# A change to a kernel

A Trainium2 kernel in Tile for eight cores. Each change is traced through the code before it is run; then its result is given, and at the end why.

## The inputs

From the reference program:

~~~python
D_MODEL = 1024
BATCH = 1
SEQ = 1024
DEPTH = 2
N_MIXERS = 2
EXPAND = 2
D_INNER = EXPAND * D_MODEL
CONF_KERNEL = 31
HEADDIM = 64
SSD_HEADS = D_INNER // HEADDIM
SSD_GROUPS = 4
D_STATE = 128
SSD_CONV = 5
CHUNK = 128
SSD_CONV_DIM = D_INNER + 2 * SSD_GROUPS * D_STATE
SSD_IN = D_INNER + SSD_CONV_DIM + 2 * SSD_HEADS
N_CONF_LAYERS = (DEPTH + 1) // 2
N_SSD_LAYERS = DEPTH // 2
EPS = 1e-5
kernel_name = "bidir_conformer_ssd_hybrid"
_drawn_inputs = setup_float32
def setup_float32(seed: int = 0) -> dict:
    key = jax.random.key(0)
    ks = jax.random.split(key, 20)
    f32 = jnp.float32
    NC, NS = N_CONF_LAYERS, N_SSD_LAYERS
    x = jax.random.normal(ks[0], (BATCH, SEQ, D_MODEL), f32)
    norm_w = 1.0 + 0.02 * jax.random.normal(ks[1], (DEPTH, D_MODEL), f32)
    final_norm_w = 1.0 + 0.02 * jax.random.normal(ks[2], (D_MODEL,), f32)
    cm_w_in = jax.random.normal(ks[3], (NC, D_MODEL, 3 * D_INNER), f32) * D_MODEL ** -0.5
    cm_dw_w = jax.random.normal(ks[4], (NC, CONF_KERNEL, D_INNER), f32) * CONF_KERNEL ** -0.5
    cm_dw_b = 0.02 * jax.random.normal(ks[5], (NC, D_INNER), f32)
    cm_ln_w = 1.0 + 0.02 * jax.random.normal(ks[6], (NC, D_INNER), f32)
    cm_ln_b = 0.02 * jax.random.normal(ks[7], (NC, D_INNER), f32)
    cm_w_out = jax.random.normal(ks[8], (NC, D_INNER, D_MODEL), f32) * D_INNER ** -0.5
    ssd_w_in = jax.random.normal(ks[9], (NS, D_MODEL, SSD_IN), f32) * D_MODEL ** -0.5
    ssd_conv_w = jax.random.normal(ks[10], (NS, SSD_CONV, SSD_CONV_DIM), f32) * SSD_CONV ** -0.5
    ssd_conv_b = 0.02 * jax.random.normal(ks[11], (NS, SSD_CONV_DIM), f32)
    u = jax.random.uniform(ks[12], (NS, 2, SSD_HEADS), f32)
    dt0 = jnp.exp(u * (math.log(0.1) - math.log(0.001)) + math.log(0.001))
    ssd_dt_bias = dt0 + jnp.log(-jnp.expm1(-dt0))
    ssd_A_log = jnp.log(jax.random.uniform(ks[13], (NS, 2, SSD_HEADS), f32, 1.0, 16.0))
    ssd_D = 1.0 + 0.1 * jax.random.normal(ks[14], (NS, SSD_HEADS), f32)
    ssd_norm_w = 1.0 + 0.02 * jax.random.normal(ks[15], (NS, D_INNER), f32)
    ssd_w_out = jax.random.normal(ks[16], (NS, D_INNER, D_MODEL), f32) * D_INNER ** -0.5
    return {"x": x, "norm_w": norm_w, "final_norm_w": final_norm_w,
            "cm_w_in": cm_w_in, "cm_dw_w": cm_dw_w, "cm_dw_b": cm_dw_b,
            "cm_ln_w": cm_ln_w, "cm_ln_b": cm_ln_b, "cm_w_out": cm_w_out,
            "ssd_w_in": ssd_w_in, "ssd_conv_w": ssd_conv_w, "ssd_conv_b": ssd_conv_b,
            "ssd_dt_bias": ssd_dt_bias, "ssd_A_log": ssd_A_log, "ssd_D": ssd_D,
            "ssd_norm_w": ssd_norm_w, "ssd_w_out": ssd_w_out}
def setup_float32(seed=0):
    import zlib
    import numpy as np
    out = dict(_drawn_inputs(seed))
    spreads = {}
    factors = {'final_norm_w': 2.783,
     'cm_dw_b': 3.303,
     'cm_ln_w': 5.369,
     'cm_ln_b': 6.457,
     'ssd_conv_b': 2.683,
     'ssd_norm_w': 3.952}
    for name, (base, spread) in spreads.items():
        noise = np.random.default_rng([zlib.crc32(name.encode()), seed]).standard_normal(out[name].shape)
        drawn = base * np.exp(spread * noise) if base else spread * noise
        out[name] = __import__('jax').numpy.asarray(drawn.astype(out[name].dtype))
    for name, factor in factors.items():
        out[name] = (out[name] * factor).astype(out[name].dtype)
    return out
def setup_inputs():
    return {k: jnp.asarray(v).astype(jnp.bfloat16) for k, v in setup_float32(0).items()}
~~~

## The kernel

This version passes the check below. Parts that the changes do not touch are left out, as marked.

~~~python
from contextlib import ExitStack
import concourse.bass as bass
from concourse import mybir
BF = mybir.dt.bfloat16
F32 = mybir.dt.float32
ACT = mybir.ActivationFunctionType
ALU = mybir.AluOpType
ENG = mybir.EngineType
G = [list(range(8))]
EPS = 1e-5
def input_shard_spec():
    return {}
def kernel(tc, ins, outs):
    nc = tc.nc
    x = ins["x"][0]
    out = outs[0][0]
    sdma = nc.sync.dma_start
    gdma = nc.gpsimd.dma_start
    with (
        tc.sbuf_pool(name="const", bufs=1) as cp,
        tc.sbuf_pool(name="big", bufs=1) as bp,
        tc.sbuf_pool(name="work", bufs=2) as wp,
        tc.psum_pool(name="psum", bufs=1) as pp,
        tc.tile_pool(name="dram", bufs=1, space=bass.MemoryType.DRAM) as dp,
        ExitStack() as order,
    ):
        def k4(name, shape):
            return bp.tile(shape, BF, name=name, tag="k4", bufs=8)
        def k2(name, shape):
            return bp.tile(shape, BF, name=name, tag="k2", bufs=8)
        def k8(name, shape):
            return bp.tile(shape, BF, name=name, tag="k8", bufs=4)
        def ps_mm(name="mm"):
            return pp.tile([128, 512], F32, name=name, tag="mm", bufs=4)
        def ps_acc(name="acc"):
            return pp.tile([128, 512], F32, name=name, tag="acc", bufs=2)
        def ps_tp(name="tp"):
            return pp.tile([128, 1024], BF, name=name, tag="tp", bufs=2)
        man = {ENG.SP, ENG.PE, ENG.Activation, ENG.Pool}
        order.enter_context(tc.manual_schedule(engines=man | {ENG.DVE}))
        xt = [k4(f"xt{i}", [128, 2, 1024]) for i in range(4)]
        for i in range(2):
            sdma(out=xt[i][:], in_=x[i * 256:(i + 1) * 256, :].rearrange("(a p) d -> p a d", p=128))
# ... lines 44 to 47 left out
        wv = [k4(f"w1_{j}", [128, 8, 256]) for j in range(3)]
# ... lines 49 to 53 left out
        dww = cp.tile([32, 256], BF, name="dww")
        nc.vector.memset(dww[:], 0.0)
        sdma(out=dww[0:31, :], in_=ins["cm_dw_w"][0][:, bass.ds(pid * 256, 256)])
        vec = cp.tile([38, 128], BF, name="vec")
# ... lines 58 to 66 left out
        sdma(out=vec[31:36, :], in_=cw[:, bass.ds(grp * 128 + odd * 512 + 2048, 128)])
        sdma(out=vec[36:38, :], in_=rows(cbias[bass.ds(pid * 256, 256)]))
        rowb = cp.tile([128, 5, 4], BF, name="rowb")
        sdma(out=rowb[:, 0:2, :], in_=ins["ssd_dt_bias"][0][:, bass.ds(pid * 4, 4)].partition_broadcast(128))
        sdma(out=rowb[:, 2:4, :], in_=ins["ssd_A_log"][0][:, bass.ds(pid * 4, 4)].partition_broadcast(128))
        sdma(out=rowb[:, 4, :], in_=ins["ssd_D"][0, bass.ds(pid * 4, 4)].partition_broadcast(128))
        lnr = k4("lnr", [128, 2048])
        onesf = cp.tile([128, 128], F32, name="onesf")
        nc.gpsimd.memset(onesf[:], 1.0)
        identf = cp.tile([128, 128], F32, name="identf")
        nc.gpsimd.affine_select(out=identf[:], in_=onesf[:], compare_op=ALU.is_equal, fill=0.0, base=0,
                                pattern=[[-1, 128]], channel_multiplier=1)
        ident = cp.tile([128, 128], BF, name="ident")
        nc.vector.tensor_copy(out=ident[:], in_=identf[:])
        mhalf = cp.tile([128, 8], F32, name="mhalf")
        nc.gpsimd.memset(mhalf[:], -0.5)
        vecn = cp.tile([16, 128], BF, name="vecn")
        gdma(out=vecn[:], in_=ins["norm_w"].rearrange("l (k p) -> (l k) p", p=128))
        onemean = cp.tile([128, 1], BF, name="onemean")
        nc.vector.memset(onemean[:], 1.0 / 2048)
        onesb = cp.tile([128, 128], BF, name="onesb")
        nc.vector.memset(onesb[:], 1.0)
        hid = cp.tile([128, 32], BF, name="hid")
# ... lines 90 to 93 left out
        ss = cp.tile([128, 8], F32, name="ss")
        rs = cp.tile([128, 8], F32, name="rs")
        dgx = k2("dgx", [128, 8, 128])
        hnT = [k8(f"hnT{h}", [128, 8, 512]) for h in range(2)]
        def sq_x(i):
            nc.scalar.activation(out=junk[:], in_=xt[i][:, 0, :], func=ACT.Square, accum_out=ss[:, 2 * i:2 * i + 1])
            nc.vector.scalar_tensor_tensor(out=h1[:], in0=xt[i][:, 1, :], scalar=1.0, in1=xt[i][:, 1, :], op0=ALU.mult, op1=ALU.mult,
                                           accum_out=ss[:, 2 * i + 1:2 * i + 2])
        def fin_x(i):
            sl = slice(2 * i, 2 * i + 2)
            nc.vector.tensor_scalar(out=rs[:, sl], in0=ss[:, sl], scalar1=1.0 / 1024, scalar2=EPS, op0=ALU.mult, op1=ALU.add)
            nc.gpsimd.tensor_tensor(out=rs[:, sl], in0=rs[:, sl], in1=mhalf[:, 0:2], op=ALU.pow)
        def dg_x(i):
            for t in (2 * i, 2 * i + 1):
                nc.vector.tensor_scalar(out=dgx[:, t, :], in0=ident[:], scalar1=rs[:, t:t + 1], scalar2=None, op0=ALU.mult)
        junk = wp.tile([128, 1024], BF, name="junk", tag="junk", bufs=1)
        h1 = bp.tile([128, 1024], F32, name="h1")
        def xpose(half):
            for k in range(8):
                ps = ps_mm("tx")
                for t in range(4):
                    i = 4 * half + t
                    nc.tensor.matmul(ps[:, t * 128:(t + 1) * 128], lhsT=xt[i // 2][:, i % 2, k * 128:(k + 1) * 128],
                                     rhs=dgx[:, i, :], start=True, stop=True)
                if k % 2 == 0:
                    nc.vector.tensor_scalar(out=hnT[half][:, k, :], in0=ps[:], scalar1=vn[:, k:k + 1], scalar2=None, op0=ALU.mult)
                else:
                    nc.scalar.activation(out=hnT[half][:, k, :], in_=ps[:], func=ACT.Copy, scale=vn[:, k:k + 1])
        def proj(w, cb, half):
            ps = ps_mm()
            for k in range(8):
                nc.tensor.matmul(ps[:], lhsT=w[:, k, cb * 128:(cb + 1) * 128], rhs=hnT[half][:, k, :], start=(k == 0), stop=(k == 7))
            return ps
        upad = []
        for cb in range(2):
# ... lines 129 to 132 left out
        def glu(cb, half, between=None):
            pv = proj(wv[0], cb, half)
            if between:
                between()
            pg = proj(wv[1], cb, half)
            th = wp.tile([128, 512], BF, name="th", tag="th")
            nc.scalar.activation(out=th[:], in_=pg[:], func=ACT.Tanh, scale=0.5)
            nc.vector.scalar_tensor_tensor(out=upad[cb][:, 15 + half * 512:15 + half * 512 + 512], in0=th[:], scalar=1.0,
                                           in1=pv[:], op0=ALU.add, op1=ALU.mult)
# ... lines 142 to 149 left out
        vn = cp.tile([128, 16], F32, name="vn")
# ... lines 151 to 158 left out
        trile = cp.tile([128, 128], F32, name="trile")
        nc.gpsimd.affine_select(out=trile[:], in_=onesf[:], compare_op=ALU.is_ge, fill=0.0, base=0,
                                pattern=[[1, 128]], channel_multiplier=-1)
        trige = cp.tile([128, 128], F32, name="trige")
        nc.gpsimd.affine_select(out=trige[:], in_=onesf[:], compare_op=ALU.is_ge, fill=0.0, base=0,
                                pattern=[[-1, 128]], channel_multiplier=1)
        NEG = -1.0e30
        negm = cp.tile([128, 2, 128], BF, name="negm")
        nc.vector.tensor_scalar(out=negm[:, 0, :], in0=trile[:], scalar1=1.0, scalar2=-NEG, op0=ALU.subtract, op1=ALU.mult)
        nc.vector.tensor_scalar(out=negm[:, 1, :], in0=trige[:], scalar1=1.0, scalar2=-NEG, op0=ALU.subtract, op1=ALU.mult)
        glu(0, 0)
        glu(1, 0, between=lambda: xpose(1))
        cst = cp.tile([16, 512], BF, name="cst")
        fzd = dp.tile([2, 33280], BF, name="fzd")
        gxd = dp.tile([8, 16, 128], BF, name="gxd")
        tsel = cp.tile([16, 2, 4], F32, name="tsel")
        for q in range(2):
            nc.gpsimd.affine_select(out=tsel[:, q, :], in_=onesf[0:16, 0:4], compare_op=ALU.is_equal, fill=0.0, base=-(8 + 4 * q),
                                    pattern=[[-1, 4]], channel_multiplier=1)
        nc.gpsimd.tensor_tensor(out=tsel[:, 0, :], in0=tsel[:, 0, :], in1=tsel[:, 1, :], op=ALU.add)
        nc.gpsimd.tensor_copy(out=cst[:].rearrange("p (a b) -> p a b", a=4), in_=tsel[:, 0, :].unsqueeze(2).broadcast_to([16, 4, 128]))
        zt = wp.tile([128, 520], BF, name="zt", tag="zt", bufs=1)
        nc.gpsimd.memset(zt[:], 0.0)
        gdma(out=fzd[:].rearrange("q (p f) -> (q p) f", p=64), in_=zt[:])
        vps = ps_tp("vps")
        nc.tensor.transpose(vps[:, 0:38], vec[:], ident[0:38, 0:38])
        vc = cp.tile([128, 38], F32, name="vc")
        nc.vector.tensor_copy(out=vc[:], in_=vps[:, 0:38])
        snw = vc[:, 16:18]
        dps = ps_tp("dps")
        for cb in range(2):
            nc.tensor.transpose(dps[:, cb * 32:(cb + 1) * 32], dww[:, cb * 128:(cb + 1) * 128], ident[0:32, 0:32])
        dwT = cp.tile([128, 2, 32], BF, name="dwT")
        nc.vector.tensor_copy(out=dwT[:], in_=dps[:, 0:64].rearrange("p (a b) -> p a b", a=2))
        dwst = cp.tile([128, 2, 4, 8], BF, name="dwst")
        for cb in range(2):
            for q in range(4):
                for cg in range(4):
                    nc.gpsimd.tensor_copy(out=dwst[32 * q:32 * q + 32, cb, cg, :], in_=dwT[32 * cg:32 * cg + 32, cb, 8 * q:8 * q + 8])
        wd = bp.tile([128, 2, 32, 32], BF, name="wd", tag="k5", bufs=1)
        for cb in range(2):
            nc.gpsimd.tensor_tensor(
                out=wd[:, cb],
                in0=dwst[:, cb].rearrange("p g i -> p (g i)").unsqueeze(2).broadcast_to([128, 32, 32]),
                in1=hid[:].unsqueeze(1).broadcast_to([128, 32, 32]), op=ALU.mult)
        wo1 = bp.tile([128, 16, 1024], BF, name="wo1", tag="k32", bufs=1)
        wo1src = ins["cm_w_out"][0].rearrange("(k p) n -> p k n", p=128)
        usts = []
        def shift(cb):
            ust = k8(f"ust{cb}", [128, 4, 1032])
            ud = dp.tile([128, 1056], BF, name=f"ud{cb}")
            sdma(out=ud[:], in_=upad[cb][:])
            for q in range(4):
                sdma(out=ust[32 * q:32 * q + 32, :, :], in_=ud[:, 8 * q:8 * q + 1032].rearrange("(g c) t -> c g t", c=32))
            usts.append(ust)
        glu(0, 1)
        xown = bp.tile([128, 1024], BF, name="xown")
        sdma(out=xown[:], in_=x[bass.ds(pid * 128, 128), :])
        sdma(out=lnr[0:1, :], in_=ins["cm_ln_w"][:, :])
        sdma(out=lnr[1:2, :], in_=ins["cm_ln_b"][:, :])
        for c in range(4):
            sdma(out=wo1[:, 4 * c:4 * c + 4, :], in_=wo1src[:, 4 * c:4 * c + 4, :])
        shift(0)
        glu(1, 1)
        shift(1)
        win2 = ins["ssd_w_in"][0].rearrange("(k p) n -> p k n", p=128)
        wbc = bp.tile([128, 8, 128], BF, name="wbc")
        sdma(out=wbc[:], in_=win2[:, :, bass.ds(grp * 128 + odd * 512 + 4096, 128)])
        wx = bp.tile([128, 8, 256], BF, name="wx")
        sdma(out=wx[:], in_=win2[:, :, bass.ds(pid * 256 + 2048, 256)])
        wzd = bp.tile([128, 8, 264], BF, name="wzd")
        sdma(out=wzd[:, :, 0:256], in_=win2[:, :, bass.ds(pid * 256, 256)])
        for d in range(2):
            sdma(out=wzd[:, :, 256 + 4 * d:260 + 4 * d], in_=win2[:, :, bass.ds(pid * 4 + (5120 + 32 * d), 4)])
        order.close()
        order.enter_context(tc.manual_schedule(engines=man))
        zs = k4("zs", [128, 8, 2, 128])
        zr = k4("zr", [128, 8, 2, 128])
        dgw = k4("dgw", [128, 16, 128])
        for i in range(16):
            nc.vector.tensor_scalar(out=dgw[:, i, :], in0=ident[:], scalar1=vc[:, i:i + 1], scalar2=None, op0=ALU.mult)
        us = [k2(f"us{cb}", [128, 8, 128]) for cb in range(2)]
        ur = [k2(f"ur{cb}", [128, 8, 128]) for cb in range(2)]
        for cb in range(2):
            for half in range(2):
                pz = proj(wv[2], cb, half)
                nc.scalar.activation(out=zs[:, half * 4:half * 4 + 4, cb, :],
                                     in_=pz[:].rearrange("p (s t) -> p s t", s=4), func=ACT.Silu)
        for cb in range(2):
            for half in range(2):
                ps = ps_acc("cv")
                for i in range(8):
                    for cg in range(4):
                        nc.tensor.matmul(ps[32 * cg:32 * cg + 32, :], lhsT=wd[:, cb, cg * 8 + i, :],
                                         rhs=usts[cb][:, cg, half * 512 + i:half * 512 + i + 512],
                                         start=(i == 0), stop=(i == 7), tile_position=(0, 32 * cg))
                nc.scalar.activation(out=us[cb][:, half * 4:half * 4 + 4, :], in_=ps[:].rearrange("p (s t) -> p s t", s=4),
                                     func=ACT.Identity, bias=vc[:, 18 + cb:19 + cb])
        with tc.collective(replica_groups=G, shared_outs=[zr[:], ur[0][:], ur[1][:]], sems=3) as cc:
            n0 = cc.remote_dma_broadcast_einops(zr[:], zs[:], remote_sem=cc.sems[0], rearrange="R p S c t -> S p R c t")
            n1 = cc.remote_dma_broadcast_einops(ur[0][:], us[0][:], remote_sem=cc.sems[1], rearrange="R p S t -> S p R t")
            n2 = cc.remote_dma_broadcast_einops(ur[1][:], us[1][:], remote_sem=cc.sems[2], rearrange="R p S t -> S p R t")
            cc.wait_inc(cc.sems[0], n0, acquire=[zr[:]])
            cc.wait_inc(cc.sems[1], n1, acquire=[ur[0][:]])
            cc.wait_inc(cc.sems[2], n2, acquire=[ur[1][:]])
        wo2 = bp.tile([128, 16, 1024], BF, name="wo2")
        nc.vector.tensor_copy(out=wo2[:, :, 0:1], in_=ur[1][:, 0, 0:16].unsqueeze(2))
        wo2src = ins["ssd_w_out"][0].rearrange("(k p) n -> p k n", p=128)
        for c in range(4):
            sdma(out=wo2[:, 4 * c:4 * c + 4, :], in_=wo2src[:, 4 * c:4 * c + 4, :])
        fnw = bp.tile([128, 1024], BF, name="fnw")
        sdma(out=fnw[:], in_=ins["final_norm_w"][:].partition_broadcast(128))
        st = ps_mm("st")
        usq = [k2(f"usq{cb}", [128, 8, 128]) for cb in range(2)]
        for cb in range(2):
            nc.vector.tensor_tensor(out=usq[cb][:], in0=ur[cb][:], in1=ur[cb][:], op=ALU.mult)
        for cb in range(2):
            for j in range(8):
                nc.tensor.matmul(st[:, 0:1], lhsT=ur[cb][:, j, :], rhs=onemean[:], start=(cb == 0 and j == 0), stop=(cb == 1 and j == 7))
        st2 = ps_mm("st2")
        for cb in range(2):
            for j in range(8):
                nc.tensor.matmul(st2[:, 0:1], lhsT=usq[cb][:, j, :], rhs=onemean[:], start=(cb == 0 and j == 0), stop=(cb == 1 and j == 7))
        lst = cp.tile([128, 4], F32, name="lst")
        nc.vector.tensor_copy(out=lst[:, 0:1], in_=st[:, 0:1])
        nc.vector.tensor_tensor(out=lst[:, 2:3], in0=lst[:, 0:1], in1=lst[:, 0:1], op=ALU.mult)
        nc.vector.tensor_tensor(out=lst[:, 2:3], in0=st2[:, 0:1], in1=lst[:, 2:3], op=ALU.subtract)
        nc.vector.tensor_scalar(out=lst[:, 2:3], in0=lst[:, 2:3], scalar1=0.0, scalar2=EPS, op0=ALU.max, op1=ALU.add)
        nc.gpsimd.tensor_tensor(out=lst[:, 3:4], in0=lst[:, 2:3], in1=mhalf[:, 0:1], op=ALU.pow)
        dgl = cp.tile([128, 128], BF, name="dgl")
        nc.vector.tensor_scalar(out=dgl[:], in0=ident[:], scalar1=lst[:, 3:4], scalar2=None, op0=ALU.mult)
        mrc = cp.tile([128, 2], BF, name="mrc")
        nc.vector.memset(mrc[:, 1:2], 1.0)
        nc.vector.scalar_tensor_tensor(out=mrc[:, 0:1], in0=lst[:, 0:1], scalar=-1.0, in1=lst[:, 3:4], op0=ALU.mult, op1=ALU.mult)
        sb2 = ps_mm("sb2")
        nc.tensor.matmul(sb2[:, 0:128], lhsT=onesb[:], rhs=dgl[:], start=True, stop=True)
        rstd = cp.tile([128, 128], BF, name="rstd")
        nc.vector.tensor_copy(out=rstd[:], in_=sb2[:, 0:128])
        mrp = ps_tp("mrp")
        nc.tensor.transpose(mrp[0:2, 0:128], mrc[:], ident[:])
        mrow = cp.tile([2, 128], BF, name="mrow")
        nc.scalar.activation(out=mrow[:], in_=mrp[0:2, 0:128], func=ACT.Copy)
        gT = k4("gT", [128, 2, 8, 128])
        po = [ps_acc(f"po{n}") for n in range(2)]
        def ln_mm(cb, q):
            sl = slice(4 * q, 4 * q + 4)
            yt = wp.tile([128, 4, 128], BF, name="yt", tag="yt")
            nc.vector.tensor_tensor(out=yt[:], in0=ur[cb][:, sl, :], in1=rstd[:].unsqueeze(1).broadcast_to([128, 4, 128]), op=ALU.mult)
            ps = ps_mm("ln")
            for j in range(4):
                s = 2 * (4 * q + j) + cb
                reg = ps[:, j * 128:(j + 1) * 128]
                nc.tensor.matmul(reg, lhsT=dgw[:, s, :], rhs=yt[:, j, :], start=True, stop=False)
                nc.tensor.matmul(reg, lhsT=lnr[0:2, s * 128:(s + 1) * 128], rhs=mrow[:], start=False, stop=True)
            sg = wp.tile([128, 4, 128], BF, name="sg", tag="sg")
            nc.scalar.activation(out=sg[:], in_=ps[:].rearrange("p (a b) -> p a b", a=4), func=ACT.Silu)
            nc.vector.tensor_tensor(out=gT[:, cb, sl, :], in0=sg[:], in1=zr[:, sl, cb, :], op=ALU.mult)
        for cb in range(2):
            for q in range(2):
                ln_mm(cb, q)
        def wo_mm(n, i):
            cb, r = i // 8, i % 8
            nc.tensor.matmul(po[n][:], lhsT=gT[:, cb, r, :], rhs=wo1[:, 2 * r + cb, n * 512:(n + 1) * 512], start=(i == 0), stop=(i == 15))
        h1b = k2("h1b", [128, 1024])
        hs = [k2(f"hs{n}", [128, 4, 128]) for n in range(2)]
        sq = cp.tile([128, 2], F32, name="sq")
        def h1_out(n):
            ns = slice(n * 512, (n + 1) * 512)
            nc.vector.tensor_tensor(out=h1b[:, ns], in0=po[n][:], in1=xown[:, ns], op=ALU.add)
            nc.vector.tensor_tensor(out=h1[:, ns], in0=po[n][:], in1=xown[:, ns], op=ALU.add)
            nc.scalar.activation(out=junk[:, 0:512], in_=h1[:, ns], func=ACT.Square, accum_out=sq[:, n:n + 1])
        def h1_t(n):
            tp = ps_tp("tph")
            for k in range(4):
                nc.tensor.transpose(tp[:, k * 128:(k + 1) * 128], h1b[:, (4 * n + k) * 128:(4 * n + k + 1) * 128], ident[:])
            nc.vector.tensor_tensor(out=hs[n][:], in0=tp[:, 0:512].rearrange("p (k t) -> p k t", k=4),
                                    in1=vn[:, 8 + 4 * n:12 + 4 * n].unsqueeze(2).broadcast_to([128, 4, 128]), op=ALU.mult)
# ... lines 336 to 345 left out
        rsm = cp.tile([128, 1], F32, name="rsm")
# ... lines 347 to 349 left out
        rsall = cp.tile([128, 8, 1], F32, name="rsall")
        rs1 = cp.tile([128, 1], F32, name="rs1")
        with tc.collective(replica_groups=G, shared_outs=[hr[0][:], hr[1][:], rsall[:]], sems=3) as cc:
# ... lines 353 to 355 left out
            n2 = cc.remote_dma_broadcast_einops(rsall[:], rs1[:], remote_sem=cc.sems[2], repeat="R p f -> S p R f")
            cc.wait_inc(cc.sems[0], n0, acquire=[hr[0][:]])
            cc.wait_inc(cc.sems[1], n1, acquire=[hr[1][:]])
            cc.wait_inc(cc.sems[2], n2, acquire=[rsall[:]])
        rowf = cp.tile([128, 20], F32, name="rowf")
        nc.vector.tensor_copy(out=rowf[:], in_=rowb[:].rearrange("p a b -> p (a b)"))
        dg = bp.tile([128, 3, 5, 128], BF, name="dg", tag="k5", bufs=1)
# ... lines 363 to 366 left out
        DI = bp.tile([128, 4, 128], BF, name="DI")
# ... lines 368 to 377 left out
        jb = [(half, ps_acc("pb")) for half in range(2)]
        def pj(job, n):
            half, ps = job
            for k in range(4):
                nc.tensor.matmul(ps[:], lhsT=wbc[:, 4 * n + k, :], rhs=hr[n][:, half * 4:half * 4 + 4, k, :],
                                 start=(n == 0 and k == 0), stop=(n == 1 and k == 3))
        dtr = cp.tile([128, 2, 8, 4], F32, name="dtr")
        def zmm(c, ps, n):
            for k in range(4):
                nc.tensor.matmul(ps[:, 0:264], lhsT=hr[n][:, c, k, :], rhs=wzd[:, 4 * n + k, :],
                                 start=(n == 0 and k == 0), stop=(n == 1 and k == 3))
        def zout(c, ps):
            nc.vector.scalar_tensor_tensor(out=dtr[:, :, c, :], in0=ps[:, 256:264].rearrange("p (d j) -> p d j", d=2),
                                           scalar=rsall[:, c, :], in1=rowf[:, 0:8].rearrange("p (d j) -> p d j", d=2), op0=ALU.mult, op1=ALU.add)
            nc.scalar.activation(out=zg[:, c, :], in_=ps[:, 0:256], func=ACT.Silu, scale=rsall[:, c, :])
        for job in jb:
            pj(job, 0)
        pz = [ps_mm("pz") for c in range(4)]
        for c in range(4):
            zmm(c, pz[c], 0)
        for job in jb:
            pj(job, 1)
        for c in range(2):
            zmm(c, pz[c], 1)
        rsb = k2("rsb", [128, 1024])
        for half in range(2):
            pr = pp.tile([128, 512], F32, name="pr", tag="tp", bufs=2)
            for t in range(4):
                c = 4 * half + t
                dr = wp.tile([128, 128], BF, name="dr", tag="dr", bufs=4)
                nc.vector.tensor_scalar(out=dr[:], in0=ident[:], scalar1=rsall[:, c, :], scalar2=None, op0=ALU.mult)
                nc.tensor.matmul(pr[:, t * 128:(t + 1) * 128], lhsT=onesb[:], rhs=dr[:], start=True, stop=True)
            nc.scalar.activation(out=rsb[:, half * 512:(half + 1) * 512], in_=pr[:], func=ACT.Copy)
        for half, ps in jb:
            nc.vector.tensor_tensor(out=rawb[:, 2 + half * 512:514 + half * 512], in0=ps[:], in1=rsb[:, half * 512:(half + 1) * 512], op=ALU.mult)
        for c in range(2, 4):
            zmm(c, pz[c], 1)
        for c in range(4):
            zout(c, pz[c])
        bown = k2("bown", [128, 1024])
        for half in range(2):
            ps = ps_acc("cv5")
            for t in range(5):
                nc.tensor.matmul(ps[:], lhsT=dg[:, 2, t, :], rhs=rawb[:, half * 512 + t:half * 512 + t + 512], start=(t == 0), stop=(t == 4))
            nc.scalar.activation(out=bown[:, half * 512:(half + 1) * 512], in_=ps[:], func=ACT.Silu, bias=vc[:, 20:21])
        late = bp.tile([128, 16, 1024], BF, name="late", tag="k32", bufs=1)
        bcall = late[:, 0:8, :]
        Hin = late[:, 8:12, :].rearrange("p a (b d e) -> p (a b) d e", b=2, d=2)
        Mall = late[:, 12:16, :].rearrange("p a (b h t) -> p (a b) h t", b=2, h=4)
        Hst = [bp.tile([128, 4, 64], F32, name=f"Hst{d}") for d in range(2)]
        for d in range(2):
            nc.gpsimd.memset(Hin[:, 0 if d == 0 else 7, d, :], 0.0)
        with tc.collective(replica_groups=G, shared_outs=[bcall], sems=1) as cc:
            n0 = cc.remote_dma_broadcast_einops(bcall, bown[:], remote_sem=cc.sems[0], repeat="R p t -> S p R t")
            cc.wait_inc(cc.sems[0], n0, acquire=[bcall])
        for c in range(4, 8):
            ps = ps_mm("pz")
# ... lines 435 to 438 left out
        tmp = cp.tile([128, 64], F32, name="tmp")
        dtv = cp.tile([128, 64], F32, name="dtv")
        lndt = cp.tile([128, 64], F32, name="lndt")
        av = cp.tile([128, 64], F32, name="av")
        arow = cp.tile([128, 8], F32, name="arow")
        dum = cp.tile([128, 1], F32, name="dum")
        def v4(t):
            return t[:].rearrange("p (d c j) -> p d c j", d=2, c=8)
        nc.vector.scalar_tensor_tensor(out=tmp[:], in0=dt2, scalar=-1.0, in1=dt2, op0=ALU.mult, op1=ALU.min)
# ... lines 448 to 455 left out
        nc.scalar.activation(out=lndt[:], in_=tmp[:], func=ACT.Ln)
        def xproj(b, half):
            ps = ps_mm("px")
            for k in range(8):
                nc.tensor.matmul(ps[:], lhsT=wx[:, k, b * 128:(b + 1) * 128], rhs=hr[k // 4][:, half * 4:half * 4 + 4, k % 4, :],
                                 start=(k == 0), stop=(k == 7))
            nc.vector.tensor_tensor(out=rawx[:, b, 2 + half * 512:514 + half * 512], in0=ps[:], in1=rsb[:, half * 512:(half + 1) * 512], op=ALU.mult)
# ... lines 463 to 470 left out
        Fc = cp.tile([128, 64], F32, name="Fc")
        nc.vector.tensor_copy(out=Fc[:], in_=pf[:, 0:64])
        Gc = cp.tile([128, 64], F32, name="Gc")
        nc.vector.tensor_tensor(out=Gc[:], in0=lndt[:], in1=Fc[:], op=ALU.subtract)
        wst = cp.tile([128, 64], F32, name="wst")
        nc.vector.tensor_tensor(out=wst[:], in0=pt[:, 0:64], in1=Gc[:], op=ALU.add)
        nc.scalar.activation(out=wst[:], in_=wst[:], func=ACT.Exp)
        dec = cp.tile([128, 64], F32, name="dec")
        nc.scalar.activation(out=dec[:], in_=pt[:, 0:64], func=ACT.Exp)
        expF = cp.tile([128, 64], F32, name="expF")
        nc.scalar.activation(out=expF[:], in_=Fc[:], func=ACT.Exp)
        fhl = cp.tile([128, 2, 128], BF, name="fhl")
        for i, src in enumerate((Fc, Gc)):
            nc.vector.tensor_copy(out=fhl[:, i, 0:64], in_=src[:])
            nc.vector.tensor_tensor(out=fhl[:, i, 64:128], in0=src[:], in1=fhl[:, i, 0:64], op=ALU.subtract)
        xch = k4("xch", [128, 2, 1024])
        GX = k4("GX", [128, 16, 128])
        nc.gpsimd.memset(GX[0:16], 1.0)
        def convx(b, half):
            ps = ps_acc("cv5x")
            for t in range(5):
                nc.tensor.matmul(ps[:], lhsT=dg[:, b, t, :], rhs=rawx[:, b, half * 512 + t:half * 512 + t + 512], start=(t == 0), stop=(t == 4))
            nc.scalar.activation(out=xch[:, b, half * 512:(half + 1) * 512], in_=ps[:], func=ACT.Silu, bias=vc[:, 36 + b:37 + b])
        xproj(1, 1)
        ptr = ps_tp("ptr")
        for i in range(2):
            nc.tensor.transpose(ptr[:, i * 128:(i + 1) * 128], fhl[:, i, :], ident[:])
        FG = cp.tile([128, 2, 128], BF, name="FG")
        nc.vector.tensor_copy(out=FG[:], in_=ptr[:, 0:256].rearrange("p (a b) -> p a b", a=2))
# ... lines 500 to 503 left out
        for b in range(2):
            for half in range(2):
                convx(b, half)
        nc.scalar.activation(out=dum[:], in_=onesf[:, 0:1], func=ACT.Exp)
        xtm = k4("xtm", [128, 8, 256])
        bcT = k4("bcT", [128, 2, 1024])
        vpid = nc.vector.partition_id()
        vgrp = vpid // 2
        nc.vector.tensor_copy(out=bcT[:], in_=bcall[:, bass.ds(vgrp * 2, 2), :])
        FX = late[0:16, 0:8, :].rearrange("p a (b n) -> p (a b) n", n=512)
        for q in range(2):
            sdma(out=FX[4 * q:4 * q + 4], in_=fzd[q, 0:32768].rearrange("(h c n) -> h c n", h=4, n=512))
        sdma(out=GX[8:16, :, :], in_=gxd[:])
        sdma(out=FX[8:16], in_=cst[8:16, :].unsqueeze(1).broadcast_to([8, 16, 512]))
        btm = k2("btm", [128, 8, 128])
        tpb = ps_tp("tpb")
        for c in range(8):
            nc.tensor.transpose(tpb[:, c * 128:(c + 1) * 128], bcT[:, 0, c * 128:(c + 1) * 128], ident[:])
        nc.vector.tensor_copy(out=btm[:], in_=tpb[:].rearrange("p (c t) -> p c t", c=8))
        for cs in ((0, 7, 1, 6), (2, 5, 3, 4)):
            tpx = ps_tp("tpx")
            for i, c in enumerate(cs):
                for b in range(2):
                    o = i * 256 + b * 128
# ... lines 528 to 533 left out
        def state(step):
            ps = ps_acc("sS")
            for d in range(2):
                c = step if d == 0 else 7 - step
                o = 32 * d + 4 * c
                xw = wp.tile([128, 4, 64], BF, name="xw", tag="xw", bufs=4)
# ... lines 540 to 542 left out
            for d in range(2):
# ... lines 544 to 546 left out
                H = Hst[d]
# ... lines 548 to 553 left out
                nc.vector.tensor_copy(out=Hin[:, cn, d, :], in_=H[:].rearrange("p h e -> p (h e)"))
        ysd = k4("ysd", [128, 8, 2, 128])
        Ms = {}
        ysum = cp.tile([128, 8], F32, name="ysum")
        def diag(c):
            cs = slice(c * 128, (c + 1) * 128)
            pcb = pp.tile([128, 512], F32, name="pcb", tag="tp", bufs=2)
            nc.tensor.matmul(pcb[:, 0:128], lhsT=bcT[:, 0, cs], rhs=bcT[:, 1, cs], start=True, stop=True)
            cb = wp.tile([128, 128], BF, name="cb", tag="cb")
            nc.scalar.activation(out=cb[:], in_=pcb[:, 0:128], func=ACT.Copy)
            Ed = []
            for d in range(2):
                pD = ps_mm("pD")
                nc.tensor.matmul(pD[:], lhsT=ident[:], rhs=negm[:, d, :].unsqueeze(1).broadcast_to([128, 4, 128]), start=True, stop=False)
                nc.tensor.matmul(pD[:], lhsT=GX[0:16, 8 * d + c, :], rhs=FX[:, 8 * d + c, :], start=False, stop=True)
                E = wp.tile([128, 512], BF, name="E", tag="E", bufs=4)
                nc.scalar.activation(out=E[:], in_=pD[:], func=ACT.Exp)
                Ed.append(E)
            M0 = wp.tile([128, 512], BF, name="M0", tag="M0")
            nc.vector.tensor_tensor(out=M0[:], in0=Ed[0][:], in1=Ed[1][:], op=ALU.add)
            M = Mall[:, c]
            nc.vector.tensor_tensor(out=M, in0=M0[:].rearrange("p (h t) -> p h t", h=4), in1=cb[:].unsqueeze(1).broadcast_to([128, 4, 128]), op=ALU.mult)
            Ms[c] = M
        def outp(c):
            cs = slice(c * 128, (c + 1) * 128)
            M = Ms[c]
            pyo = ps_mm("pyo")
            nc.tensor.matmul(pyo[:], lhsT=bcT[:, 1, cs], rhs=Hin[:, c].rearrange("p d e -> p (d e)"), start=True, stop=True)
            pyd = ps_acc("pyd")
            for h in range(4):
# ... lines 584 to 586 left out
            yo = wp.tile([128, 2, 4, 64], F32, name="yo", tag="yo")
            nc.vector.tensor_tensor(out=yo[:], in0=pyo[:].rearrange("p (d h e) -> p d h e", d=2, h=4),
                                    in1=v4(expF)[:, :, c, :].unsqueeze(3).broadcast_to([128, 2, 4, 64]), op=ALU.mult)
            y2 = wp.tile([128, 256], F32, name="y2", tag="y2")
            nc.gpsimd.tensor_tensor(out=y2[:], in0=yo[:, 0].rearrange("p h e -> p (h e)"), in1=yo[:, 1].rearrange("p h e -> p (h e)"), op=ALU.add)
            y3 = wp.tile([128, 256], BF, name="y3", tag="y3")
            nc.vector.tensor_tensor(out=y3[:], in0=y2[:], in1=pyd[:, 0:256], op=ALU.add)
            yg = wp.tile([128, 256], BF, name="yg", tag="yg")
            nc.vector.tensor_tensor(out=yg[:], in0=y3[:], in1=zg[:, c, :], op=ALU.mult)
            jk = wp.tile([128, 256], BF, name="jk", tag="jk", bufs=1)
            nc.scalar.activation(out=jk[:], in_=yg[:], func=ACT.Square, accum_out=ysum[:, c:c + 1])
            return yg
        def ytr(c, yg):
            pyt = ps_tp("pyt")
            for b in range(2):
                nc.tensor.transpose(pyt[:, b * 128:(b + 1) * 128], yg[:, b * 128:(b + 1) * 128], ident[:])
            for b in range(2):
                nc.scalar.activation(out=ysd[:, c, b, :], in_=pyt[:, b * 128:(b + 1) * 128], func=ACT.Copy, scale=snw[:, b:b + 1])
        pend = []
        def out_step(c):
            pend.append((c, outp(c)))
            if len(pend) > 1:
                ytr(*pend.pop(0))
# ... lines 610 to 613 left out
        ysr = cp.tile([128, 8], F32, name="ysr")
        with tc.collective(replica_groups=G, shared_outs=[yr[:], ysr[:]], sems=2) as cc:
            n0 = cc.remote_dma_broadcast_einops(yr[:], ysd[:], remote_sem=cc.sems[0], rearrange="R p S c t -> S p R c t")
            n1 = cc.remote_dma_broadcast_einops(ysr[:].unsqueeze(2), ysum[:].unsqueeze(2), remote_sem=cc.sems[1], rearrange="R p S t -> S p R t")
            cc.wait_inc(cc.sems[0], n0, acquire=[yr[:]])
            cc.wait_inc(cc.sems[1], n1, acquire=[ysr[:]])
        yrf = yr[:].rearrange("p r c t -> p (r c) t")
        po = [ps_acc(f"pq{n}") for n in range(2)]
        for n in range(2):
            for s in range(16):
                nc.tensor.matmul(po[n][:], lhsT=yrf[:, s, :], rhs=wo2[:, s, n * 512:(n + 1) * 512], start=(s == 0), stop=(s == 15))
        t2 = cp.tile([128, 4], F32, name="t2")
        nc.vector.reduce_sum(out=t2[:, 0:1], in_=ysr[:], axis=mybir.AxisListType.X)
        nc.vector.tensor_scalar(out=t2[:, 0:1], in0=t2[:, 0:1], scalar1=1.0 / 2048, scalar2=EPS, op0=ALU.mult, op1=ALU.add)
        nc.gpsimd.tensor_tensor(out=t2[:, 1:2], in0=t2[:, 0:1], in1=mhalf[:, 0:1], op=ALU.pow)
        sq3 = cp.tile([128, 2], F32, name="sq3")
        hw = bp.tile([128, 512], F32, name="hw", tag="k2", bufs=8)
        ob = k2("ob", [128, 1024])
        for n in range(2):
            ns = slice(n * 512, (n + 1) * 512)
            nc.vector.scalar_tensor_tensor(out=h1[:, ns], in0=po[n][:], scalar=t2[:, 1:2], in1=h1[:, ns], op0=ALU.mult, op1=ALU.add)
            nc.scalar.activation(out=junk[:, 0:512], in_=h1[:, ns], func=ACT.Square, accum_out=sq3[:, n:n + 1])
            if n == 0:
                nc.gpsimd.tensor_tensor(out=hw[:], in0=h1[:, ns], in1=fnw[:, ns], op=ALU.mult)
        nc.vector.tensor_tensor(out=t2[:, 2:3], in0=sq3[:, 0:1], in1=sq3[:, 1:2], op=ALU.add)
        nc.vector.tensor_scalar(out=t2[:, 2:3], in0=t2[:, 2:3], scalar1=1.0 / 1024, scalar2=EPS, op0=ALU.mult, op1=ALU.add)
        nc.gpsimd.tensor_tensor(out=t2[:, 3:4], in0=t2[:, 2:3], in1=mhalf[:, 0:1], op=ALU.pow)
        nc.vector.scalar_tensor_tensor(out=ob[:, 512:1024], in0=h1[:, 512:1024], scalar=t2[:, 3:4], in1=fnw[:, 512:1024], op0=ALU.mult, op1=ALU.mult)
        nc.scalar.activation(out=ob[:, 0:512], in_=hw[:], func=ACT.Copy, scale=t2[:, 3:4])
        oall = late[:, 0:8, :]
        with tc.collective(replica_groups=G, shared_outs=[oall], sems=1) as cc:
            n0 = cc.remote_dma_broadcast_einops(oall, ob[:], remote_sem=cc.sems[0], repeat="R p f -> S p R f")
            cc.wait_inc(cc.sems[0], n0, acquire=[oall])
        sdma(out=out.rearrange("(r p) f -> p r f", p=128), in_=oall)
~~~

## The check

Each version is built for the chip and then run in the instruction-level simulator with its race detector on. The run must end, and the outputs must be finite and agree with the reference within bounds. A version can fail by a data race, a semaphore race, a deadlock, NaN or inf, wrong values, a read of memory that it has not written, or a refusal by the build. The simulator fills memory that was never written with NaN and refuses most reads of bytes that still belong to an earlier tile. Tile gives a tile its slot at its first write; tiles of one tag take their slots in the order in which the code first writes them, while other ready work may be reordered; a deadlock over slots is found when the kernel is built.

## Change 1, to the kernel above

~~~diff
--- before.py
+++ after.py
@@ -25,9 +25,9 @@
         ExitStack() as order,
     ):
         def k4(name, shape):
-            return bp.tile(shape, BF, name=name, tag="k4", bufs=8)
+            return bp.tile(shape, BF, name=name, tag="k4", bufs=7)
         def k2(name, shape):
-            return bp.tile(shape, BF, name=name, tag="k2", bufs=8)
+            return bp.tile(shape, BF, name=name, tag="k2", bufs=10)
         def k8(name, shape):
             return bp.tile(shape, BF, name=name, tag="k8", bufs=4)
         def ps_mm(name="mm"):
@@ -70,7 +70,13 @@
         sdma(out=rowb[:, 0:2, :], in_=ins["ssd_dt_bias"][0][:, bass.ds(pid * 4, 4)].partition_broadcast(128))
         sdma(out=rowb[:, 2:4, :], in_=ins["ssd_A_log"][0][:, bass.ds(pid * 4, 4)].partition_broadcast(128))
         sdma(out=rowb[:, 4, :], in_=ins["ssd_D"][0, bass.ds(pid * 4, 4)].partition_broadcast(128))
-        lnr = k4("lnr", [128, 2048])
+        warm = cp.tile([128, 512], BF, name="warm")
+        nc.vector.memset(warm[:], 0.5)
+        def keep_warm(n):
+            ps = pp.tile([128, 512], F32, name="wps", tag="tp", bufs=2)
+            for _ in range(n):
+                nc.tensor.matmul(ps[:], lhsT=warm[:, 0:128], rhs=warm[:], start=True, stop=True)
+        keep_warm(15)
         onesf = cp.tile([128, 128], F32, name="onesf")
         nc.gpsimd.memset(onesf[:], 1.0)
         identf = cp.tile([128, 128], F32, name="identf")
@@ -177,7 +183,7 @@
                                     pattern=[[-1, 4]], channel_multiplier=1)
         nc.gpsimd.tensor_tensor(out=tsel[:, 0, :], in0=tsel[:, 0, :], in1=tsel[:, 1, :], op=ALU.add)
         nc.gpsimd.tensor_copy(out=cst[:].rearrange("p (a b) -> p a b", a=4), in_=tsel[:, 0, :].unsqueeze(2).broadcast_to([16, 4, 128]))
-        zt = wp.tile([128, 520], BF, name="zt", tag="zt", bufs=1)
+        zt = wp.tile([128, 520], BF, name="zt", tag="E", bufs=4)
         nc.gpsimd.memset(zt[:], 0.0)
         gdma(out=fzd[:].rearrange("q (p f) -> (q p) f", p=64), in_=zt[:])
         vps = ps_tp("vps")
@@ -201,6 +207,8 @@
                 out=wd[:, cb],
                 in0=dwst[:, cb].rearrange("p g i -> p (g i)").unsqueeze(2).broadcast_to([128, 32, 32]),
                 in1=hid[:].unsqueeze(1).broadcast_to([128, 32, 32]), op=ALU.mult)
+        lnr = k4("lnr", [128, 2048])
+        nc.gpsimd.memset(lnr[:], 0.0)
         wo1 = bp.tile([128, 16, 1024], BF, name="wo1", tag="k32", bufs=1)
         wo1src = ins["cm_w_out"][0].rearrange("(k p) n -> p k n", p=128)
         usts = []
@@ -219,32 +227,30 @@
         for c in range(4):
             sdma(out=wo1[:, 4 * c:4 * c + 4, :], in_=wo1src[:, 4 * c:4 * c + 4, :])
         shift(0)
-        glu(1, 1)
-        shift(1)
         win2 = ins["ssd_w_in"][0].rearrange("(k p) n -> p k n", p=128)
         wbc = bp.tile([128, 8, 128], BF, name="wbc")
         sdma(out=wbc[:], in_=win2[:, :, bass.ds(grp * 128 + odd * 512 + 4096, 128)])
         wx = bp.tile([128, 8, 256], BF, name="wx")
         sdma(out=wx[:], in_=win2[:, :, bass.ds(pid * 256 + 2048, 256)])
+        glu(1, 1)
+        shift(1)
         wzd = bp.tile([128, 8, 264], BF, name="wzd")
         sdma(out=wzd[:, :, 0:256], in_=win2[:, :, bass.ds(pid * 256, 256)])
         for d in range(2):
             sdma(out=wzd[:, :, 256 + 4 * d:260 + 4 * d], in_=win2[:, :, bass.ds(pid * 4 + (5120 + 32 * d), 4)])
         order.close()
         order.enter_context(tc.manual_schedule(engines=man))
-        zs = k4("zs", [128, 8, 2, 128])
-        zr = k4("zr", [128, 8, 2, 128])
+        zs = [k2(f"zs{cb}", [128, 8, 128]) for cb in range(2)]
+        us = [k2(f"us{cb}", [128, 8, 128]) for cb in range(2)]
+        zr = [k2(f"zr{cb}", [128, 8, 128]) for cb in range(2)]
+        ur = [k2(f"ur{cb}", [128, 8, 128]) for cb in range(2)]
         dgw = k4("dgw", [128, 16, 128])
         for i in range(16):
             nc.vector.tensor_scalar(out=dgw[:, i, :], in0=ident[:], scalar1=vc[:, i:i + 1], scalar2=None, op0=ALU.mult)
-        us = [k2(f"us{cb}", [128, 8, 128]) for cb in range(2)]
-        ur = [k2(f"ur{cb}", [128, 8, 128]) for cb in range(2)]
-        for cb in range(2):
-            for half in range(2):
-                pz = proj(wv[2], cb, half)
-                nc.scalar.activation(out=zs[:, half * 4:half * 4 + 4, cb, :],
-                                     in_=pz[:].rearrange("p (s t) -> p s t", s=4), func=ACT.Silu)
-        for cb in range(2):
+        def zproj(cb, half):
+            pz = proj(wv[2], cb, half)
+            nc.scalar.activation(out=zs[cb][:, half * 4:half * 4 + 4, :], in_=pz[:].rearrange("p (s t) -> p s t", s=4), func=ACT.Silu)
+        def conv31(cb):
             for half in range(2):
                 ps = ps_acc("cv")
                 for i in range(8):
@@ -254,13 +260,18 @@
                                          start=(i == 0), stop=(i == 7), tile_position=(0, 32 * cg))
                 nc.scalar.activation(out=us[cb][:, half * 4:half * 4 + 4, :], in_=ps[:].rearrange("p (s t) -> p s t", s=4),
                                      func=ACT.Identity, bias=vc[:, 18 + cb:19 + cb])
-        with tc.collective(replica_groups=G, shared_outs=[zr[:], ur[0][:], ur[1][:]], sems=3) as cc:
-            n0 = cc.remote_dma_broadcast_einops(zr[:], zs[:], remote_sem=cc.sems[0], rearrange="R p S c t -> S p R c t")
-            n1 = cc.remote_dma_broadcast_einops(ur[0][:], us[0][:], remote_sem=cc.sems[1], rearrange="R p S t -> S p R t")
-            n2 = cc.remote_dma_broadcast_einops(ur[1][:], us[1][:], remote_sem=cc.sems[2], rearrange="R p S t -> S p R t")
-            cc.wait_inc(cc.sems[0], n0, acquire=[zr[:]])
-            cc.wait_inc(cc.sems[1], n1, acquire=[ur[0][:]])
-            cc.wait_inc(cc.sems[2], n2, acquire=[ur[1][:]])
+        zproj(0, 0)
+        zproj(0, 1)
+        zproj(1, 0)
+        conv31(0)
+        conv31(1)
+        zproj(1, 1)
+        keep_warm(4)
+        with tc.collective(replica_groups=G, shared_outs=[t[:] for t in zr + ur], sems=4) as cc:
+            parts = [(zr[0], zs[0]), (ur[0], us[0]), (ur[1], us[1]), (zr[1], zs[1])]
+            incs = [cc.remote_dma_broadcast_einops(r[:], m[:], remote_sem=cc.sems[i], rearrange="R p S t -> S p R t") for i, (r, m) in enumerate(parts)]
+            for i, (r, m) in enumerate(parts):
+                cc.wait_inc(cc.sems[i], incs[i], acquire=[r[:]])
         wo2 = bp.tile([128, 16, 1024], BF, name="wo2")
         nc.vector.tensor_copy(out=wo2[:, :, 0:1], in_=ur[1][:, 0, 0:16].unsqueeze(2))
         wo2src = ins["ssd_w_out"][0].rearrange("(k p) n -> p k n", p=128)
@@ -287,7 +298,8 @@
         nc.gpsimd.tensor_tensor(out=lst[:, 3:4], in0=lst[:, 2:3], in1=mhalf[:, 0:1], op=ALU.pow)
         dgl = cp.tile([128, 128], BF, name="dgl")
         nc.vector.tensor_scalar(out=dgl[:], in0=ident[:], scalar1=lst[:, 3:4], scalar2=None, op0=ALU.mult)
-        mrc = cp.tile([128, 2], BF, name="mrc")
+        mrc = cp.tile([128, 128], BF, name="mrc")
+        nc.vector.memset(mrc[:], 0.0)
         nc.vector.memset(mrc[:, 1:2], 1.0)
         nc.vector.scalar_tensor_tensor(out=mrc[:, 0:1], in0=lst[:, 0:1], scalar=-1.0, in1=lst[:, 3:4], op0=ALU.mult, op1=ALU.mult)
         sb2 = ps_mm("sb2")
@@ -295,9 +307,9 @@
         rstd = cp.tile([128, 128], BF, name="rstd")
         nc.vector.tensor_copy(out=rstd[:], in_=sb2[:, 0:128])
         mrp = ps_tp("mrp")
-        nc.tensor.transpose(mrp[0:2, 0:128], mrc[:], ident[:])
-        mrow = cp.tile([2, 128], BF, name="mrow")
-        nc.scalar.activation(out=mrow[:], in_=mrp[0:2, 0:128], func=ACT.Copy)
+        nc.tensor.transpose(mrp[:, 0:128], mrc[:], ident[:])
+        mrow = cp.tile([128, 128], BF, name="mrow")
+        nc.scalar.activation(out=mrow[:], in_=mrp[:, 0:128], func=ACT.Copy)
         gT = k4("gT", [128, 2, 8, 128])
         po = [ps_acc(f"po{n}") for n in range(2)]
         def ln_mm(cb, q):
@@ -309,10 +321,10 @@
                 s = 2 * (4 * q + j) + cb
                 reg = ps[:, j * 128:(j + 1) * 128]
                 nc.tensor.matmul(reg, lhsT=dgw[:, s, :], rhs=yt[:, j, :], start=True, stop=False)
-                nc.tensor.matmul(reg, lhsT=lnr[0:2, s * 128:(s + 1) * 128], rhs=mrow[:], start=False, stop=True)
+                nc.tensor.matmul(reg, lhsT=lnr[:, s * 128:(s + 1) * 128], rhs=mrow[:], start=False, stop=True)
             sg = wp.tile([128, 4, 128], BF, name="sg", tag="sg")
             nc.scalar.activation(out=sg[:], in_=ps[:].rearrange("p (a b) -> p a b", a=4), func=ACT.Silu)
-            nc.vector.tensor_tensor(out=gT[:, cb, sl, :], in0=sg[:], in1=zr[:, sl, cb, :], op=ALU.mult)
+            nc.vector.tensor_tensor(out=gT[:, cb, sl, :], in0=sg[:], in1=zr[cb][:, sl, :], op=ALU.mult)
         for cb in range(2):
             for q in range(2):
                 ln_mm(cb, q)
@@ -404,7 +416,7 @@
             pr = pp.tile([128, 512], F32, name="pr", tag="tp", bufs=2)
             for t in range(4):
                 c = 4 * half + t
-                dr = wp.tile([128, 128], BF, name="dr", tag="dr", bufs=4)
+                dr = wp.tile([128, 128], BF, name="dr", tag="dr", bufs=2)
                 nc.vector.tensor_scalar(out=dr[:], in0=ident[:], scalar1=rsall[:, c, :], scalar2=None, op0=ALU.mult)
                 nc.tensor.matmul(pr[:, t * 128:(t + 1) * 128], lhsT=onesb[:], rhs=dr[:], start=True, stop=True)
             nc.scalar.activation(out=rsb[:, half * 512:(half + 1) * 512], in_=pr[:], func=ACT.Copy)
@@ -485,6 +497,7 @@
             nc.vector.tensor_tensor(out=fhl[:, i, 64:128], in0=src[:], in1=fhl[:, i, 0:64], op=ALU.subtract)
         xch = k4("xch", [128, 2, 1024])
         GX = k4("GX", [128, 16, 128])
+        nc.gpsimd.memset(GX[:], 0.0)
         nc.gpsimd.memset(GX[0:16], 1.0)
         def convx(b, half):
             ps = ps_acc("cv5x")
@@ -510,7 +523,7 @@
         vpid = nc.vector.partition_id()
         vgrp = vpid // 2
         nc.vector.tensor_copy(out=bcT[:], in_=bcall[:, bass.ds(vgrp * 2, 2), :])
-        FX = late[0:16, 0:8, :].rearrange("p a (b n) -> p (a b) n", n=512)
+        FX = late[:, 0:8, :].rearrange("p a (b n) -> p (a b) n", n=512)
         for q in range(2):
             sdma(out=FX[4 * q:4 * q + 4], in_=fzd[q, 0:32768].rearrange("(h c n) -> h c n", h=4, n=512))
         sdma(out=GX[8:16, :, :], in_=gxd[:])
@@ -565,7 +578,7 @@
             for d in range(2):
                 pD = ps_mm("pD")
                 nc.tensor.matmul(pD[:], lhsT=ident[:], rhs=negm[:, d, :].unsqueeze(1).broadcast_to([128, 4, 128]), start=True, stop=False)
-                nc.tensor.matmul(pD[:], lhsT=GX[0:16, 8 * d + c, :], rhs=FX[:, 8 * d + c, :], start=False, stop=True)
+                nc.tensor.matmul(pD[:], lhsT=GX[:, 8 * d + c, :], rhs=FX[:, 8 * d + c, :], start=False, stop=True)
                 E = wp.tile([128, 512], BF, name="E", tag="E", bufs=4)
                 nc.scalar.activation(out=E[:], in_=pD[:], func=ACT.Exp)
                 Ed.append(E)
@@ -627,7 +640,7 @@
         nc.vector.tensor_scalar(out=t2[:, 0:1], in0=t2[:, 0:1], scalar1=1.0 / 2048, scalar2=EPS, op0=ALU.mult, op1=ALU.add)
         nc.gpsimd.tensor_tensor(out=t2[:, 1:2], in0=t2[:, 0:1], in1=mhalf[:, 0:1], op=ALU.pow)
         sq3 = cp.tile([128, 2], F32, name="sq3")
-        hw = bp.tile([128, 512], F32, name="hw", tag="k2", bufs=8)
+        hw = bp.tile([128, 512], F32, name="hw", tag="k2", bufs=10)
         ob = k2("ob", [128, 1024])
         for n in range(2):
             ns = slice(n * 512, (n + 1) * 512)
~~~

### Trace

1. Hunks in order.
- `k4` goes from 8 slots to 7, `k2` from 8 to 10.
- The early `lnr` goes. In come `warm` [128,512] BF, a DVE memset, `keep_warm` with PSUM tag "tp", and `keep_warm(15)`.
- `zt` moves from tag "zt" (1 slot) to tag "E" (4 slots).
- `lnr` is now allocated after `wd`, with a Pool memset of all 128 rows.
- `glu(1, 1)` and `shift(1)` move behind the `wbc` and `wx` loads.
- `zs`, `zr` become two k2 tiles each; `zproj` and `conv31` are functions called in a new order; `keep_warm(4)`; the collective takes 4 outputs and 4 semaphores.
- `mrc` is [128,128], zeroed; the transpose and `mrow` are 128 rows; the `lnr` operand is all 128 rows; `gT` reads `zr[cb]`.
- `dr` goes from 4 slots to 2.
- `GX` is zeroed on all partitions, `FX` spans 128 partitions, the diag matmul contracts over 128.
- `hw` says `bufs=10`.

2. Space. k4 loses a slot of 4112 bytes (`rawx` is its largest tile), k2 gains 2 × 2112 = 4224 (`upad`). `warm` adds 1024, `mrc` goes from 4 to 256 bytes, `mrow` stays 256 per partition. The "zt" slot of 1040 goes, and "E" grows from 1024 to 1040 in 4 slots, +64. `dr` loses 2 × 256 = 512. Net: −4112 + 4224 + 1024 + 252 − 1040 + 64 − 512 = −100 bytes. With each slot rounded to 32 bytes it is −4128 + 4224 + 1024 + 224 − 1056 + 128 − 512 = −96. The change does not grow SBUF. The PSUM tags stay 4 + 2 + 2 = 8 banks; `wps` is 512 fp32 = 2 KiB, one bank, as the Trainium skill's PSUM page sets the limit of a matmul output.

3. k4 with 7 slots. First writes: xt0–3 and w1_0–2 (slots 1–7), then `lnr`. Must `lnr` wait for something later than itself? `nc.gpsimd.memset(lnr[:], 0.0)` comes after `glu(1, 0, between=lambda: xpose(1))`. `xpose(0)` reads xt0 and xt1 and must precede `glu(0, 0)`, which reads `hnT[0]`; `xpose(1)` reads xt2 and xt3. All printed readers of xt come earlier in the code; `xown` is its own tile. Pool stops at the memset until a slot frees, and the PE work that frees it needs nothing behind the memset on Pool. No cycle.

4. k4 later: `dgw` and `gT` take two more xt slots. w1_0 and w1_1 free after `glu(1, 1)`, w1_2 after `zproj(1, 1)`. Then come `rawx`, `GX` (Pool memset, before the ACT writes of `xch`), `xch`, `bcT`, `xtm`, `ysd`, and `yr`; the allocations of `rawx` and `yr` are left out. By then `lnr`, `dgw`, `gT` have been read by `ln_mm` and `wo_mm`. With `zg`, also left out and a k4 tile, that is 8 late tiles, but `rawx` has its last readers in `convx`, before `yr` is written. The old set had 8 slots with `zs` and `zr` in it; these two left.

5. k2 with 10 slots. `hw` is 512 × 4 = 2048 bytes, within the k2 slot, and its `bufs=10` matches. No wait points forward.

6. `keep_warm`. `warm` is written by `nc.vector.memset(warm[:], 0.5)` before the first matmul reads it. Fifteen matmuls with `start=True, stop=True` write one bank, on one engine; the TensorE page says matmuls start and complete in program order. No one reads `wps`, so its slot frees with the last writer. The second call uses a slot whose readers (`vc`, `dwT` copies) lie earlier. Could another engine touch the bank? Only the holder of the slot, and a later holder waits for the release.

7. `zt` in "E". 128 × 520 = 66560 = 2 × 33280, so the zero fill still covers `fzd`. The `E` tiles of diag come much later and declare `bufs=4` too; the slot is freed by the `gdma` completing. Closed.

8. `lnr` writes: Pool zeroes rows 0–127, then `sdma(out=lnr[0:1, :]` and `lnr[1:2, :]` overwrite two rows. These overlap the memset, so Tile orders them. Sync stands at those two loads until Pool has passed `wd`; `wd` needs `dwT` and so `dww`, loaded earlier on sync. No cycle with `shift(0)` behind.

9. The moved `glu(1, 1)`: `wbc` and `wx` are untagged tiles without earlier holders. `ust1` is the fourth k8 tile (hnT0, hnT1, ust0, ust1) of 4 slots. `wzd` stays behind. Nothing reads `usts[1]` before `conv31(1)`.

10. zproj and conv31. `zproj(0, 0)` writes `zs[0][:, 0:4, :]`, `(0, 1)` writes 4:8, `(1, 0)` writes `zs[1]` 0:4, and the last call `(1, 1)` writes 4:8; all four are present. `conv31(0)` and `conv31(1)` fill both halves of each `us`. The pattern [128,4,128] matches `"p (s t) -> p s t", s=4`. The four pz tiles rotate over mm slots that ACT frees in order.

11. The collective. `parts` holds i = 0 (zr0, zs0), 1 (ur0, us0), 2 (ur1, us1), 3 (zr1, zs1). Send i increments `cc.sems[i]`; the wait uses `cc.sems[i], incs[i]` and acquires that same `r`. No semaphore has two senders within a core's list. All four outputs are in `shared_outs`. The rearrange `"R p S t -> S p R t"` on [128,8,128] is the form `us` had. Does `zr[cb][:, sl, :]` equal the old `zr[:, sl, cb, :]`? Old channel block cb, source core r: yes. How the builder draws a fourth semaphore is not printed; nothing shown limits it to 3.

12. LayerNorm matmul. `mrc` is zeroed, column 1 set to 1, column 0 set to −mean·rstd, all on DVE with overlapping writes that Tile tracks. The transpose gives row 0 and row 1, rows 2–127 zero. With `lnr` rows 2–127 zero, the 128-row product equals the 2-row one. Left unzeroed, NaN would enter through `mrc`, and the read of `lnr` rows 2–127 would be refused; both memsets cover all rows. `mrp[:, 0:128]` lies within the 1024-column BF tile, and a transpose output in the input dtype is legal.

13. `dr` with 2 slots: dr(t) waits for matmul(t−2), earlier in PE order, whose own inputs are `onesb` and dr(t−2). `pr` has two slots, and the second half waits for nothing behind it. Closed.

14. Diag. GX rows 16–127 are 0 from `nc.gpsimd.memset(GX[:], 0.0)`; then rows 0–15 become 1 and rows 8–15 take `gxd`. The `sdma` writers of `gxd` and `fzd` are in lines left out, unchanged. What are FX rows 16–127? `FX = late[:, 0:8, :]` is the same range as `bcall`, all 128 partitions and 8 × 1024 elements, filled by the collective and acquired with `acquire=[bcall]`. Those are Silu outputs, finite, and 0 × finite adds 0. `late` is a single tile, so no earlier tile's bytes are met.

15. Ordering of that wider read: `bcT` copies `bcall` before the FX DMAs overwrite rows 0–15. The PE read of rows 16–127 follows the acquire. Later `oall` rewrites the range; it is listed in `shared_outs`, so the local reads, tracked on `late`, come before it is offered to peers. Indices `8 * d + c` run 0..15 of 16. Mall and Hin lie at 8:16 of `late`, apart.

16. Weighing. No place gave a fault. The riskiest new access is the read of FX rows 16–127, closed by `cc.wait_inc(cc.sems[0], n0, acquire=[bcall])` together with the GX memset. Next is the 7-slot k4 pool, closed by the removal of `zs` and `zr` from it. Residual doubt lies in the left-out allocations and the fourth semaphore. The forecast is a pass.

Verdict before the run: it passes the check (chance of passing: 87 in 100).

### Result

The version passed the check.

## Why change 1 passed

A near version deadlocked:

~~~text
concourse.bass_interp.DeadlockException: Deadlock detected!
Tile lnr_142 (needed by I-143, InstMemset from kernel.py::74) is waiting for a slot of tag 'k4' of pool 'big' (bufs=7); all of that tag's slots are held by w1_0_118, w1_1_119, w1_2_120, xt0_110, xt1_111, xt2_112, xt3_113.
If the tiles on a line above must be live at the same time, raise bufs= for their tag or give some of them another tag.
Core 0, ins I-163, InstMemset from kernel.py::83 deadlocked waiting for instruction I-143, InstMemset from kernel.py::74 to start in instruction I-163
[cut]
~~~

From that version to this one:

~~~diff
--- before.py
+++ after.py
@@ -71,6 +71,4 @@
         sdma(out=rowb[:, 2:4, :], in_=ins["ssd_A_log"][0][:, bass.ds(pid * 4, 4)].partition_broadcast(128))
         sdma(out=rowb[:, 4, :], in_=ins["ssd_D"][0, bass.ds(pid * 4, 4)].partition_broadcast(128))
-        lnr = k4("lnr", [128, 2048])
-        nc.gpsimd.memset(lnr[:], 0.0)
         warm = cp.tile([128, 512], BF, name="warm")
         nc.vector.memset(warm[:], 0.5)
@@ -210,4 +208,6 @@
                 in0=dwst[:, cb].rearrange("p g i -> p (g i)").unsqueeze(2).broadcast_to([128, 32, 32]),
                 in1=hid[:].unsqueeze(1).broadcast_to([128, 32, 32]), op=ALU.mult)
+        lnr = k4("lnr", [128, 2048])
+        nc.gpsimd.memset(lnr[:], 0.0)
         wo1 = bp.tile([128, 16, 1024], BF, name="wo1", tag="k32", bufs=1)
         wo1src = ins["cm_w_out"][0].rearrange("(k p) n -> p k n", p=128)
~~~

The place most easily broken is the slot that `lnr` takes. With `bufs=7`, tag k4 is already full when `lnr` is first written: xt0 to xt3 and w1_0 to w1_2 hold all seven, as the message lists. `lnr` is therefore the eighth tile and must wait for an xt tile to be released.

In the near version `nc.gpsimd.memset(lnr[:], 0.0)` stood before `nc.gpsimd.memset(onesf[:], 1.0)`. Pool is in `manual_schedule`, so its instructions keep code order. But `onesf` feeds `identf`, then `ident`, then `dgx`, and the matmuls of `xpose` that read xt need `dgx`. The memset waited for xt's readers, and those readers waited for Pool work queued behind the memset. The message shows it: I-163, a memset, waits for I-143, the `lnr` memset, to start. Counted from line 71 in the diff's header, `kernel.py::83` of the near version is the `onesf` memset, so I-163 is that memset.

Here the memset follows `wd`, after `glu(1, 0, between=lambda: xpose(1))`. All Pool work that `xpose` needs is ahead of it, so xt slots free without it. The rule, that a first write takes the slot and waits for one, comes from the message and the stated behaviour of Tile.

On a chip. No chip run of this version is shown, and a pass in the simulator leaves that open.

The trace in hindsight. The forecast was right, and step 3 decided it: it counted seven holders before `lnr` and found that the PE work freeing xt "needs nothing behind the memset on Pool".

The conclusions hold, but at least two reasons are false. Step 16 says the 7-slot k4 pool is closed by the removal of `zs` and `zr`; the near version had the same removal and still deadlocked, so it is the place of the `lnr` memset that closes it. Step 14 says that `late` is a single tile, so no earlier tile's bytes are met; `late` shares tag k32, with `bufs=1`, with `wo1` and takes over its bytes. The read is safe because the collective fills all of `late[:, 0:8, :]` first.

Step 3 did not name the Pool chain from `onesf` to `dgx` that makes the position matter. Step 4 rests on left-out allocations (`yr`, `zg`, `rawx`), step 14 on left-out writers of `gxd` and `fzd`, and step 11 left open how a fourth semaphore is drawn; the pass settles these for the check. Step 16 ranked the `FX` read as riskiest and the k4 pool second; the near version's run shows the pool failing.

To carry over. When a change cuts a tag's slots and adds a first write on an engine kept in code order, list the slot holders at that point and check that at least one slot is freed by readers that do not depend on work queued behind that write on the same engine.
